# A change to a kernel

A Trainium2 kernel in raw Bass. Each change is traced through the code before it is run; then its result is given, and at the end why.

## The inputs

From the reference program:

~~~python
D_MODEL = 1024
BATCH = 1
SEQ = 256
DEPTH = 1
GRID_W = 64
CTX_LEN = 256
BLK = 128
WINDOW = 128
ROPE_BASE = 10000.0
EPS = 1e-6
NEG = -1e30
A_HEADS = 8
A_KV = 2
A_DH = 64
B_GROUPS = 4
B_DG = 64
B_CHUNK = 128
C_HEADS = 4
C_DQ = 32
C_DV = 64
D_MIX = A_HEADS * A_DH + B_GROUPS * B_DG + C_HEADS * C_DV
OFF_AQ = 0
OFF_AK = OFF_AQ + A_HEADS * A_DH
OFF_AV = OFF_AK + A_KV * A_DH
OFF_BU = OFF_AV + A_KV * A_DH
OFF_BV = OFF_BU + B_GROUPS * B_DG
OFF_CQ = OFF_BV + B_GROUPS * B_DG
OFF_CK = OFF_CQ + C_HEADS * 2 * C_DQ
OFF_CV = OFF_CK + C_HEADS * 2 * C_DQ
D_IN = OFF_CV + C_HEADS * C_DV
MOE_GROUPS = 4
MOE_PER_GROUP = 4
N_EXPERTS = MOE_GROUPS * MOE_PER_GROUP
MOE_TOPK = 2
D_EXPERT = 512
DEPTH_2 = 2
HEAD_DIM = 64
ROPE_DIM = HEAD_DIM // 4
ROPE_THETA = 500000.0
Q_BLOCK = 128
NEG_INF = -1e30
RMS_EPS = 1e-6
NSA_HEADS = 4
NSA_CMP_LEN = 32
NSA_CMP_STRIDE = 16
NSA_CMP_HIDDEN = 128
NSA_SEL_LEN = 64
NSA_SEL_TOPK = 16
NSA_WINDOW = 512
NSA_FORCE_SCORE = 1e4
FOX_HEADS = 6
def setup_inputs(seed=0):
    out = dict(first_inputs(seed))
    for name, value in second_inputs(seed + 1).items():
        if name != "x":
            out[name + "_2"] = value
    return out
def setup_inputs(seed=0):
    import zlib
    import numpy as np
    out = dict(_drawn_inputs(seed))
    spreads = {}
    factors = {'b_ada': 6.269,
     'g_mix': 8.0,
     'sink': 8.0,
     'bs_tok': 8.0,
     'g_tok': 8.0,
     'lam_q1': 64.0,
     'lam_k1': 8.0,
     'lam_q2': 8.0,
     'lam_k2': 8.0,
     'g_sub': 64.0,
     'g_ffn': 8.0,
     'b_rg': 8.0,
     'b_re': 27.483,
     'g_final': 106.017,
     'norm_g_2': 10.852,
     'nsa_cmp_pe_2': 64.0,
     'ada_b_2': 5.283,
     'nsa_cmp_w1_2': 3.788,
     'nsa_cmp_w2_2': 3.224,
     'fox_f_bias_2': 3.517}
    for name, (base, spread) in spreads.items():
        noise = np.random.default_rng([zlib.crc32(name.encode()), seed]).standard_normal(out[name].shape)
        drawn = base * np.exp(spread * noise) if base else spread * noise
        out[name] = jnp.asarray(drawn.astype(out[name].dtype))
    for name, factor in factors.items():
        out[name] = (out[name] * factor).astype(out[name].dtype)
    return out
~~~

## The kernel

This version passes the check below. Parts that the changes do not touch are left out, as marked.

~~~python
from contextlib import ExitStack
import numpy as np
import concourse.bass as bass
from concourse import mybir
F32 = mybir.dt.float32
F32R = mybir.dt.float32r
BF16 = mybir.dt.bfloat16
ACT = mybir.ActivationFunctionType
ALU = mybir.AluOpType
AX = mybir.AxisListType
P = 128
S = 256
NT = S // P
D = 1024
DC = D // P
UNIT = 2048
RING = 3
# ... lines 18 to 25 left out
MG, MPG = 4, 4
# ... lines 27 to 30 left out
LAYERS = 2
FF = 2816
FFN_GROUPS = FF // GW
NSA_H, DIL_H, FOX_H, HD = 4, 6, 6, 64
# ... lines 35 to 38 left out
QKV = 3072
C_DQ, C_DK, C_NQ, C_KS, C_KW, C_KS2, C_KC = 0, 384, 768, 1024, 1088, 1152, 1216
C_VC, C_VS, C_VW, C_FQ, C_FK, C_FV, C_DV, C_G, C_F = 1280, 1344, 1408, 1472, 1856, 2240, 2624, 3008, 3020
N_ROT = 20
T_COLS = ([C_DQ + 128 * i for i in range(3)] + [C_DK + 128 * i for i in range(3)] + [C_NQ, C_NQ + 128]
          + [C_KS, C_KW, C_KC] + [C_FQ + 128 * i for i in range(3)] + [C_FK + 128 * i for i in range(3)])
T_DQ, T_DK, T_NQ, T_SW, T_WS, T_CV, T_FQ, T_FK = 0, 3, 6, 8, 9, 10, 11, 14
T_SCALED = {0, 1, 2, 6, 7, 11, 12, 13}
NTB = len(T_COLS)
# ... lines 48 to 60 left out
    at, n = {}, 0
    for name, width in fields:
        at[name] = slice(n, n + width)
        n += width
    return at, n
S1, S1_W = columns([("c", 8), ("cc", 8), ("c2", 8), ("gmix", 8), ("gffn", 8), ("bada", 48 + 72 * LAYERS), ("wr", 160), ("br", 20),
                    ("sink", 8), ("lam", 128), ("gtok", 256), ("gsub", 64), ("ws", 512), ("bs", 4)])
S2, S2_W = columns([("pe", 32), ("w2", 192), ("ng", 24), ("fb", 6)])
K1, K1_W = columns([("id", 128), ("ones", 128), ("tri", 128), ("cosA", 64), ("sinA", 64), ("cosC", 32), ("sinC", 32),
                    ("cos2", 16), ("sin2", 16), ("code", 20), ("cmpm", 32), ("cmp01", 32), ("cmpno", 2), ("half", 2), ("eps", 2)])
class Signal:
    def __init__(self, sem, per=1):
        self.sem, self.per = sem, per
        self.up = (sem, 1)
    def at(self, k=0, layer=0):
        return self.sem, layer * self.per + (k + 1)
def bass_network(nc, W, AD, x_in, ctx_in, s1_in, s2_in, k1_in, masks_in, gf_in, out):
    with ExitStack() as ctx:
        def sb(name, shape, dt=F32):
            return ctx.enter_context(nc.sbuf_tensor(name, shape, dt))
        def sem(name):
            return ctx.enter_context(nc.semaphore(name))
        def sig(name, per=1):
            return Signal(sem(name), per)
# ... lines 85 to 90 left out
        xn = sb("xn", [P, NT, D])
        hhi = sb("hhi", [P, DC, S], F32R)
        hlo = sb("hlo", [P, DC, S], F32R)
        zr = sb("zr", [P, 2, DC, S], F32R)
        row = sb("row", [P, D])
        s1 = sb("s1", [P, S1_W])
        s2_all = sb("s2_all", [P, LAYERS, S2_W])
        s2 = sb("s2", [P, S2_W])
# ... lines 99 to 115 left out
        PS = ctx.enter_context(nc.psum_tensor("PS", [P, 8, 512], F32))
        ident, ones, tri = k1[:, K1["id"]], k1[:, K1["ones"]], k1[:, K1["tri"]]
# ... lines 118 to 138 left out
        qj = z(0, 2 * QKV).rearrange("p (t n) -> p t n", t=2)
        tb = z(6144, NTB * S).rearrange("p (b n) -> p b n", b=NTB)
        mg = z(6144, 2048).rearrange("p (t n) -> p t n", t=2)
# ... lines 142 to 148 stand in the diff
        hi_ready, lo_ready, unit_used = sem("hi_ready"), sem("lo_ready"), sem("unit_used")
        ada_landed = [sem("ada_landed0"), sem("ada_landed1")]
        ada_used, ada_used_pe = sem("ada_used"), sem("ada_used_pe")
        acc_step = sem("acc_step")
        ada_sum, ada_out, ada_rows_out, ada_cols, mod_ready = (
            sig(n) for n in ("ada_sum", "ada_out", "ada_rows_out", "ada_cols", "mod_ready"))
        small_in, mask_in, x_landed, s2_landed, gf_landed, out_landed = (
            sem(n) for n in ("small_in", "mask_in", "x_landed", "s2_landed", "gf_landed", "out_landed"))
        const_made = sig("const_made")
        silu_done, gated, h_made, hhi_done, hlo_done, y_sum = (
            sem(n) for n in ("silu_done", "gated", "h_made", "hhi_done", "hlo_done", "y_sum"))
# ... lines 160 to 165 left out
        def conv_hi(act, c, e=0):
            s = c % RING
            act.wait_ge(landed[s], e * 16 + 16 * (c // RING + 1))
            if not (isinstance(e, int) and c + 3 * e < RING):
                act.wait_ge(unit_used, e * 3 + (c - RING + 1))
            nc.scalar.activation(whi[:, s], raw[:, s], ACT.Copy).then_inc(hi_ready, 1)
        def conv_lo(dve, c, e=0):
            s = c % RING
            dve.wait_ge(hi_ready, e * 3 + (c + 1))
            nc.vector.tensor_tensor(wlo[:, s], raw[:, s], whi[:, s].bitcast(F32), ALU.subtract).then_inc(lo_ready, 1)
        def unit(pe, c, e=0):
            pe.wait_ge(lo_ready, e * 3 + (c + 1))
            return whi[:, c % RING], wlo[:, c % RING]
# ... lines 179 to 187 left out
        def half_steps(dve, v, i, e=0):
# ... lines 189 to 191 left out
            for k in range(4):
                n = 4 * i + k
                w, c, a = ada[:, i, 512 * k:512 * k + 512], cs[:, cond + n:cond + n + 1], acc[:, v % 2]
                if n == 0:
                    if vv >= 2:
                        dve.wait_ge(ada_sum.sem, e * 2 + (vv - 1))
# ... lines 198 to 205 left out
        def half_sum(pe, v, bank, e=0):
            vv = v - PE_HALVES
            pe.wait_ge(ada_used, e * 4 + (2 * vv + 2))
            if vv >= 2:
                pe.wait_ge(ada_out.sem, e * 2 + (vv - 1))
# ... lines 211 to 214 left out
        def half_out(dve, v, bank, e=0):
            dve.wait_ge(ada_sum.sem, e * 2 + (v - PE_HALVES + 1))
            b0 = S1["bada"].start
            if isinstance(e, int):
                dst = mod1[:, 4 * v:4 * v + 4] if v < B1_HALVES else mod2[:, 4 * (v - B1_HALVES):4 * (v - B1_HALVES) + 4]
                bias = s1[:, b0 + 4 * v:b0 + 4 * v + 4]
            else:
                dst = mod2[:, bass.ds(e * 8 + 4 * (v - B1_HALVES), 4)]
                bias = s1[:, bass.ds(e * 8 + (b0 + 4 * v), 4)]
            nc.vector.tensor_tensor(dst, PS[:, bank, 0:4], bias, ALU.add).then_inc(*ada_out.up)
        def mm3(out_, ah, al, bh, bl, start, stop, check=False):
# ... lines 226 to 234 stand in the diff
            return ins
        def rows_product(u, kk, xh, xl, bank, start, stop, check=False):
            wh, wl = (w.rearrange("p (k n) -> p k n", k=2)[:, kk] for w in u)
            for t in range(NT):
                for half in range(2):
                    ins = mm3(PS[:, bank + 2 * t + half], xh[:, t * P:(t + 1) * P], xl[:, t * P:(t + 1) * P],
# ... lines 241 to 250 left out
        def norm_act(act, N, k, l, src, dst):
# ... lines 252 to 255 left out
            nc.scalar.activation(dst[:, 0], src[:, 0], ACT.Copy, scale=st[:, 4:5]).then_inc(*N.xa.up)
        def norm_pool(pool, N, k, l):
# ... lines 258 to 260 left out
            nc.gpsimd.tensor_tensor(st[:, 4:6], st[:, 2:4], k1[:, K1["half"]], ALU.pow).then_inc(*N.rstd.up)
        def norm_dve(dve, N, k, l, src, dst):
            dve.wait_ge(*N.rstd.at(k, l))
            nc.vector.tensor_scalar(dst[:, 1], src[:, 1], st[:, 5:6], None, ALU.mult).then_inc(*N.xd.up)
        def turn(pe, done, src, bank, n):
            for c in range(n):
# ... lines 267 to 269 left out
                if c % 2:
                    ins.then_inc(*done.up)
# ... lines 272 to 275 left out
        def spread_act(act, N, k, l, hi, shift, bank, am_):
            act.wait_ge(*N.am.at(k, l))
            for b in range(4):
                act.wait_ge(*N.turned.at(4 * k + b, l))
                for c in range(2):
                    ins = nc.scalar.activation(hi[:, 2 * b + c], PS[:, bank + b, c * 256:(c + 1) * 256], ACT.Identity,
                                               scale=am_[:, 2 * b + c:2 * b + c + 1], bias=shift[:, 2 * b + c:2 * b + c + 1])
                ins.then_inc(*N.hi.up)
        def factors_dve(dve, N, scale, g, am_):
            nc.vector.scalar_tensor_tensor(am_[:, :], scale, 1.0, g, ALU.add, ALU.mult).then_inc(*N.am.up)
# ... lines 286 to 297 left out
        def split_act(act, turned, hi_sig, base, n, l):
            for b in range(n):
                act.wait_ge(*turned.at(base + b, l))
                nc.scalar.activation(hhi[:, 2 * b:2 * b + 2].rearrange("p c n -> p (c n)"), PS[:, b],
                                     ACT.Copy).then_inc(*hi_sig.up)
# ... lines 303 to 310 left out
        def gate_pool(pool, N, k, l):
            pool.wait_ge(*N.gcol.at(k, l))
            nc.gpsimd.tensor_tensor(diag, mid(ident, [P, DC, P]), bc(gcol[:, :], [P, DC, P]), ALU.mult).then_inc(*N.diag.up)
# ... lines 314 to 319 left out
        def gate_act(act, N, k, l):
            act.wait_ge(*N.row_mm.at(k, l))
            nc.scalar.activation(row[:, :], PS[:, 4:6].rearrange("p b n -> p (b n)"), ACT.Copy).then_inc(*N.row.up)
        def residual(dve, done, y_at):
# ... lines 324 to 330 left out
            ins.then_inc(*done.up)
        def at_gate(c0, g):
            return c0 + (3 * g - 1 if g else 0)
        def pe_gate_up(pe, g, c0, E0, h0, e=0):
            for j in range(2):
                wh, wl = (w.rearrange("p (k n) -> p k n", k=DC) for w in unit(pe, at_gate(c0, g) + j, E0 + e * 2))
# ... lines 337 to 342 left out
        def pe_down(pe, g, c, E0, h0, e=0):
# ... lines 344 to 355 left out
        def act_silu(act, g, c0, E0, h0, moe, e=0):
# ... lines 357 to 361 left out
        def act_hi(act, g, c_down, E0, h0, e=0):
# ... lines 363 to 453 left out
        IN_UNITS = [(OFF_AK, 0), (OFF_CK, 256), (OFF_CV, 512), (OFF_AQ, None), (OFF_AQ + 256, None), (OFF_CQ, None),
# ... lines 455 to 466 left out
        def bc(ap, shape):
            return ap.unsqueeze(len(shape) - 1).to_broadcast(shape)
# ... lines 469 to 480 left out
        def a_scores(p):
            t, j = (p % 16) // 8, p % 8
            if p < 16:
                r = slice(64 * (j % 2), 64 * (j % 2) + 64)
                kv = j % 2
# ... lines 486 to 495 left out
        gates = sm[:, 40:72].rearrange("p (t g j) -> p t g j", t=2, g=MG)
# ... lines 497 to 575 left out
        def pe_block1(pe):
# ... lines 577 to 596 left out
            for u in range(8):
                both = unit(pe, u)
                for src in ("c", "x"):
# ... lines 600 to 604 left out
                    xh, xl = (hhi, hlo) if src == "x" else (zhi, zlo)
# ... lines 606 to 682 left out
        def act_block1(act):
# ... lines 684 to 698 left out
            for u in range(8):
                for src in ("c", "x"):
                    if (u, src) in FILL:
                        if src == "c":
                            act.wait_ge(*proj_mm.at(u))
                            dst = pc[:, :, IN_UNITS[u][1]:IN_UNITS[u][1] + 256]
                        else:
                            act.wait_ge(unit_used, u + 1)
                            dst = pj[:, :, IN_UNITS[u][0]:IN_UNITS[u][0] + 256]
# ... lines 708 to 781 left out
            nc.gpsimd.tensor_tensor(vstat[:, 8:16], vstat[:, 0:8], k1[:, K1["half"]][:, 0:1].to_broadcast([P, 8]),
                                    ALU.pow).then_inc(*vn_scale.up)
            for t in range(NT):
                pool.wait_ge(*yc_var.at(t))
                nc.gpsimd.tensor_tensor(vstat[:, 4:8], vstat[:, 0:4], k1[:, K1["half"]][:, 0:1].to_broadcast([P, 4]),
                                        ALU.pow).then_inc(*yc_scale.up)
# ... lines 788 to 802 left out
        def dve_block1(dve):
# ... lines 804 to 817 left out
            cols = PS[:, 6, 0:32].rearrange("p (c s) -> p s c", s=2)
# ... lines 819 to 874 left out
            def finish(f):
# ... lines 876 to 904 left out
                nc.vector.tensor_scalar(vstat[:, 0:4], vstat[:, 0:4], 1.0 / C_V, EPS, ALU.mult, ALU.add).then_inc(*yc_var.up)
# ... lines 906 to 910 left out
            for i in range(PASSES + 3):
# ... lines 912 to 918 left out
                if i in (7, 15):
                    dve.drain()
                    t = i // 8
                    nc.vector.tensor_tensor(stmp[:, 8 * t:8 * t + 8], s1[:, S1["sink"]], nms[:, 8 * t:8 * t + 8],
                                            ALU.add).then_inc(*sink_sum.up)
# ... lines 924 to 946 left out
        def final_norm(dve, k, dst, done):
            dve.wait_ge(*N3.rstd.at(k))
            dve.wait_ge(gf_landed, 16 * (k + 1))
            for t in range(NT):
                ins = nc.vector.scalar_tensor_tensor(dst[:, t], xs[:, t], st[:, 4 + t:5 + t], gfin, ALU.mult, ALU.mult)
            ins.then_inc(*done.up)
# ... lines 953 to 965 stand in the diff
        ac = acc[:, :, :].rearrange("p a n -> p (a n)")
        ct, e16, hidc, kcs, vcs, m8, s8, r8, lnd, lmx, lsm = (
            ac[:, 512:768].rearrange("p (t n) -> p t n", t=2), ac[:, 128:256], ac[:, 256:288], ac[:, 320:336],
# ... lines 969 to 980 stand in the diff
                h = p % 4
                r = slice(64 * (h % 2), 64 * (h % 2) + 64)
                k = (T_SW if h % 2 == 0 else T_WS) if p < 4 else (T_WS if h % 2 == 0 else T_SW)
                return tb[r, T_NQ + h // 2], tb[r, k], 0, C_VS if p < 4 else C_VW
            h = p - 8 if p < 14 else p - 14
            r = slice(64 * (h % 2), 64 * (h % 2) + 64)
# ... lines 987 to 991 left out
        def pe_norm2(pe, k, l):
# ... lines 993 to 995 left out
            pe.wait_ge(*N2.row.at(k, l))
        def pe_layer(pe, l):
# ... lines 998 to 1001 left out
            for j in range(3):
                project(unit(pe, QK0 + j, E0), hhi, hlo, j).then_inc(unit_used, 1)
            with pe.Fori(0, 3) as i:
# ... lines 1005 to 1019 stand in the diff
            nc.tensor.matmul(PS[:, 3, 6:12], ones, lf[:, 0:6], start=True, stop=False)
            nc.tensor.matmul(PS[:, 3, 6:12], tri, lf[:, 6:12], start=False, stop=True).then_inc(*B["cum_mm"].up)
# ... lines 1022 to 1044 stand in the diff
                    o = 128 + 16 * ((h // 2) * 2 + t)
# ... lines 1046 to 1051 stand in the diff
            ins.then_inc(*B["cp_mm"].up)
            pe.wait_ge(*B["cp_out"].at(0, l))
            for i in range(8):
                ins = nc.tensor.matmul(PS[:, 7, 64 * i:64 * i + 64], pc2[:, P * i:P * i + P], vcs, start=True, stop=True)
            ins.then_inc(*B["oc_mm"].up)
            pe.wait_ge(mask_in, 32)
            pe.wait_ge(*B["fox_rows"].at(0, l))
            for i in range(PASSES2 + 2):
                if i < PASSES2:
# ... lines 1061 to 1072 left out
                if 1 <= i <= PASSES2:
# ... lines 1074 to 1077 left out
                    for n, c in enumerate((0, 256, 384)):
                        ins = nc.tensor.transpose(PS[:, 2 + p % 2, n * P:(n + 1) * P], pr2[:, p % 2, c:c + P], ident)
                    ins.then_inc(*B["p2_turned"].up)
# ... lines 1081 to 1086 stand in the diff
                    for t in range(NT):
                        for c in range(t + 1):
                            ins = nc.tensor.matmul(PS[:, bank, 64 * (slot + t):64 * (slot + t) + 64],
# ... lines 1090 to 1103 stand in the diff
            for kk in range(2):
                ins = rows_product(u, kk, hhi[:, kk], hlo[:, kk], 4, kk == 0, kk == 1)
            ins.then_inc(unit_used, 1)
            u = unit(pe, BR0 + 1, E0)
            rows_product(u, 0, hhi[:, 2], hlo[:, 2], 0, True, True).then_inc(*B["dil_mm"].up)
            pe.wait_ge(*B["br_out"].at(0, l))
            rows_product(u, 1, hhi[:, 3], hlo[:, 3], 4, True, False).then_inc(unit_used, 1)
# ... lines 1111 to 1113 left out
            ins.then_inc(unit_used, 1)
# ... lines 1115 to 1117 left out
            for w in range(4):
# ... lines 1119 to 1121 left out
                ins.then_inc(unit_used, 1)
# ... lines 1123 to 1128 left out
        def act_layer(act, l):
# ... lines 1130 to 1135 left out
            with act.Fori(0, 4) as i:
                for j in range(3):
                    act.wait_ge(unit_used, (E0 + i) * 3 + (QK0 + j + 1))
# ... lines 1139 to 1164 stand in the diff
                    if i >= 2:
                        act.wait_ge(*B["p2_turned"].at(i - 2, l))
                    for t in range(NT):
                        n = 2 * i + t
                        o = slice(256 * t, 256 * t + P * (t + 1))
# ... lines 1170 to 1195 stand in the diff
            split_act(act, B["y2_turned"], B["y2_hi"], 3, 4, l)
            for u in range(4):
                conv_hi(act, WO0 + u + RING, E0)
            act.wait_ge(*N2.x_new.at(2, l))
            act_norm2(act, 2, l)
            hidden_act(act, FFN_GROUPS, FF1, E0, l * (2 * FFN_GROUPS) + MOE_GROUPS + FFN_GROUPS, False)
        def pool_layer(pool, l):
# ... lines 1203 to 1208 stand in the diff
            norm_dve(dve, N2, k, l, xs, xn)
            spread_dve(dve, N2, k, l, hhi, hlo, modl[:, 24 * k:24 * k + 8], 0, am)
        def dve_layer(dve, l):
# ... lines 1212 to 1228 left out
            rope(dve, nc.vector, (x[:, :, :, 0:8], x[:, :, :, 8:16]), c, s_, [rt2[:, i] for i in range(4)]).then_inc(*B["rope2"].up)
            fz2 = fz.rearrange("p (t n) -> p t n", t=2)
            nc.vector.tensor_tensor(fz2, qj[:, :, C_F:C_F + 6], mid(s2[:, S2["fb"]], [P, 2, 6]), ALU.add)
            dve.drain()
# ... lines 1233 to 1260 stand in the diff
            nc.vector.tensor_copy(ct[:, :, 32:38], cum).then_inc(*B["cum_out"].up)
            dve.wait_ge(*B["cb_hi"].at(0, l))
# ... lines 1263 to 1275 stand in the diff
                                        PS[:, 6 + b, 128:192].rearrange("p (a n) -> p a n", a=2),
                                        mid(k1[:, K1["cmpm"]], [P, 2, 32]), ALU.add)
# ... lines 1278 to 1281 left out
            nc.vector.tensor_tensor(e8, e8, bc(m8, [P, 8, 16]), ALU.subtract).then_inc(*B["cs_sub"].up)
            dve.wait_ge(*B["cs_exp"].at(0, l))
            e4 = e16.rearrange("p (i n) -> p i n", i=4)
            nc.vector.tensor_tensor(e4, e4, mid(k1[:, K1["cmp01"]], [P, 4, 32]), ALU.mult).then_inc(*B["cs_done"].up)
# ... lines 1286 to 1289 left out
            nc.vector.tensor_tensor(s42, s42, mid(k1[:, K1["cmpno"]], [P, 4, 2]), ALU.add)
            dve.drain()
            nc.vector.reciprocal(r8, s8)
            dve.drain()
            gv = ge.rearrange("p (t a b k) -> p k b a t", t=2, a=2, b=2)
# ... lines 1295 to 1302 stand in the diff
                gk = ge.rearrange("p (t h k) -> p k h t", t=2, h=4)
                for b in range(2):
# ... lines 1305 to 1312 stand in the diff
                dve.drain()
                nc.vector.tensor_tensor(parts[0], parts[0], parts[1], ALU.add)
                dve.drain()
                for b in range(2):
                    nc.vector.tensor_tensor(
                        xn[:, :, 0:256].rearrange("p t (a b n) -> p b a t n", a=2, b=2)[:, b],
                        parts[0].rearrange("p (a b t n) -> p b a t n", a=2, b=2, t=2)[:, b],
                        parts[2].rearrange("p (b a t n) -> p b a t n", a=2, b=2, t=2)[:, b], ALU.add)
            for i in range(PASSES2):
                dve.wait_ge(*B["s2_mm"].at(i, l))
                nc.vector.tensor_reduce(nm2[:, 2 * i:2 * i + 2], PS[:, i % 2].rearrange("p (t n) -> p t n", t=2), AX.X, ALU.max,
# ... lines 1324 to 1329 stand in the diff
            dve.drain()
            nc.vector.tensor_reduce(lmx, lw.rearrange("p (g x) -> p x g", g=3), AX.X, ALU.max)
# ... lines 1332 to 1341 left out
            nc.vector.reciprocal(rd2[:, 28:40], den2[:, 28:40])
            dve.drain()
# ... lines 1344 to 1356 stand in the diff
                                        .unsqueeze(3).to_broadcast([P, n, 2, 64]), ALU.mult)
            dve.drain()
            nc.vector.tensor_tensor(dp[0], dp[0], dp[1], ALU.add)
# ... lines 1360 to 1376 stand in the diff
                ins.then_inc(*B["br_out"].up)
            dve.wait_ge(unit_used, E0 * 3 + (BR0 + 1))
            branch(0, 4, mg)
            conv_lo(dve, BR0 + RING, E0)
# ... lines 1381 to 1383 left out
            dve.wait_ge(unit_used, E0 * 3 + (BR0 + 3))
# ... lines 1385 to 1396 left out
        def _(sp):
            sp.dma_start(s1[:, :], s1_in).then_inc(small_in, 16)
# ... lines 1399 to 1413 left out
            sp.dma_start(gfin, gf_in[0:1, :].to_broadcast([P, D])).then_inc(gf_landed, 16)
# ... lines 1415 to 1426 left out
            sp.dma_start(gfin, gf_in[1:2, :].to_broadcast([P, D])).then_inc(gf_landed, 16)
# ... lines 1428 to 1487 left out
def wide(w):
    return w.reshape(DC, P, -1, 256).transpose(2, 1, 0, 3).reshape(-1, P, UNIT)
def tall(w):
    return w.reshape(-1, 2, P, D).transpose(0, 2, 1, 3).reshape(-1, P, UNIT)
def hidden_order(gate, up, down):
    n = len(gate)
    seq = [gate[0], up[0]]
# ... lines 1495 to 1503 left out
def kernel(**inputs):
# ... lines 1505 to 1511 left out
    seq = []
# ... lines 1513 to 1517 left out
    gate, up, down = [], [], []
# ... lines 1519 to 1524 left out
    fq = dq + 3 * 384
    kv = lambda i: np.arange(nkv + 64 * i, nkv + 64 * i + 64)
# ... lines 1527 to 1529 left out
    for l in range(LAYERS):
        ffn = []
        for f in range(2):
            w, wo = a["ffn_w_in_2"][l, f], a["ffn_w_out_2"][l, f]
            ffn.append(hidden_order(list(wide(w[:, :FF])), list(wide(w[:, FF:])), list(tall(wo))))
        m = a["mix_w_in_2"][l]
        qkv = np.zeros((D, QKV), np.float32)
# ... lines 1537 to 1543 stand in the diff
    stream = np.stack(seq)
    ada = np.concatenate([halves(a["w_ada"][0])] + [halves(a["ada_w_2"][l]) for l in range(LAYERS)])
    s1 = np.zeros((P, S1_W), np.float32)
    put = lambda name, v: s1.__setitem__((slice(None), S1[name]), v)
# ... lines 1548 to 1562 left out
    s2 = np.zeros((LAYERS, P, S2_W), np.float32)
    for l in range(LAYERS):
        s2[l][:, S2["pe"]] = a["nsa_cmp_pe_2"][l].transpose(0, 2, 1).reshape(P, 32)
        w2 = a["nsa_cmp_w2_2"][l]
# ... lines 1567 to 1579 left out
~~~

## The check

Each version is built for the chip and then run in the instruction-level simulator with its race detector on. The run must end, and the outputs must be finite and agree with the reference within bounds. A version can fail by a data race, a semaphore race, a deadlock, NaN or inf, wrong values, a read of memory that it has not written, or a refusal by the build. The simulator fills memory that was never written with NaN and refuses most reads of bytes that still belong to an earlier tile. The race detector takes semaphore waits and drains, with what follows from them, as order. Queue order serves between TensorE's matmuls and transposes, except in the row-tile case below; on another engine it does not order a compute instruction's write after an earlier compute instruction's read, whatever the distance. It also counts as data races, when nothing orders them, two engines on one PSUM bank and 32-partition quadrant, reads included; two matmuls from different row tiles of one tiling mode into one bank and quadrant; and two Pool instructions in which different Q7 cores both read or both write the same 16 partitions, the cores being counted from each operand's start partition. A wait on an engine's compute instruction covers its earlier compute instructions. Most reads of SBUF or PSUM bytes last written under another tensor's name are refused, padding included.

## Change 1, to the kernel above

~~~diff
--- before.py
+++ after.py
@@ -142,7 +142,7 @@
         a2 = ada[:, :, :].rearrange("p r n -> p (r n)")
         pr2 = a2[:, 0:1024].rearrange("p (b n) -> p b n", b=2)
         pt2 = a2[:, 1024:2048].rearrange("p (b n) -> p b n", b=2)
-        rt2 = a2[:, 2048:2048 + 4 * 2 * N_ROT * 8].rearrange("p (k t h n) -> p k t h n", k=4, t=2, h=N_ROT)
+        rt2 = xn[:, :, :].rearrange("p t n -> p (t n)")[:, 0:4 * 2 * N_ROT * 8].rearrange("p (k t h n) -> p k t h n", k=4, t=2, h=N_ROT)
         fl, fr = a2[:, 2048:2048 + 1536].rearrange("p (h n) -> p h n", h=6), a2[:, 3584:3840]
         mt2 = [a2[:, 2048 * i:2048 * i + 2048].rearrange("p (t n) -> p t n", t=2) for i in range(2)]
         landed = [sem(f"unit_landed{i}") for i in range(RING)]
@@ -226,9 +226,9 @@
             nc.tensor.matmul(out_, ah, bh, start=start, stop=False, skip_group_check=check)
             nc.tensor.matmul(out_, ah, bl, start=False, stop=False, skip_group_check=check)
             return nc.tensor.matmul(out_, al, bh, start=False, stop=stop, skip_group_check=check)
-        def project(u, xh, xl, bank):
+        def project(u, xh, xl, bank, tiles=range(NT)):
             wh, wl = (w.rearrange("p (k n) -> p k n", k=DC) for w in u)
-            for t in range(NT):
+            for t in tiles:
                 for k in range(DC):
                     ins = mm3(PS[:, bank, t * 256:(t + 1) * 256], xh[:, k, t * P:(t + 1) * P], xl[:, k, t * P:(t + 1) * P],
                               wh[:, k], wl[:, k], k == 0, k == DC - 1)
@@ -953,13 +953,13 @@
         N2 = Norm("n2", 3)
         names = {"q_out": 12, "rope2": 1, "fox_abs": 1, "fox_ln": 1, "fox_log": 1, "cum_mm": 1, "cum_out": 1, "cum_turned": 1,
                  "fox_rows": 1, "tb_mm": 17, "tb_act": 9, "tb_dve": 8, "cb_made": 1, "cb_hi": 1, "cb_lo": 1,
-                 "hid_made": 1, "ck_mm": 1, "ck_out": 1, "cs_mm": 1, "cs_sub": 1, "cs_exp": 1, "cs_done": 1, "cp_mm": 1,
+                 "hid_made": 1, "ck_mm": 1, "ck_out": 1, "cs_mm": 1, "cs_sub": 1, "zeroed": 1, "hid_turned": 1, "hid_act": 1, "oc_out": 1, "sig_done": 3, "cs_exp": 1, "cs_done": 1, "cp_mm": 1,
                  "cp_out": 1, "oc_mm": 1, "s2_mm": 20, "negmax2": 20, "exp2": 20, "p2_turned": 20, "pt2_out": 20, "pv2": 20,
                  "ya_done": 1, "den_ln": 1, "lse_sub": 1, "lse_exp": 1, "m_out": 12, "y2_turned": 7, "y2_hi": 7,
                  "y2_lo": 7, "dil_mm": 1, "br_out": 3, "y2_made": 1}
         B = {n: sig(n, per) for n, per in names.items()}
         PASSES2 = 20
-        FILL_BANK = (4, 5, 6, 7, 4)
+        FILL_BANK = (4, 5, 6, 4, 5)
         ORDER2 = list(range(11, 17)) + list(range(11))
         nm2, den2, rd2, fz, fe, lf, ge, fac = (sm[:, 0:40], sm[:, 40:80], sm[:, 80:120], sm[:, 120:132], sm[:, 132:144],
                                                sm[:, 144:156], sm[:, 156:180], sm[:, 180:256])
@@ -969,12 +969,22 @@
             ac[0:16, 336:400], ac[:, 400:408], ac[:, 408:416], ac[:, 416:424], ac[:, 424:436], ac[:, 436:440], ac[:, 440:444])
         w8 = [ac[:, 448 + 8 * i:456 + 8 * i] for i in range(3)]
         lw = ac[:, 480:492]
-        cb = a2[:, 1024:1536]
-        cb_hi, cb_lo = (zr[:, i, 0:2].rearrange("p c n -> p (c n)") for i in range(2))
-        pc2 = qj[0:16, 0, 0:1024]
+        cb = a2[:, 1024:2048]
+        cb_hi, cb_lo = (zr[:, i, 0:4].rearrange("p c n -> p (c n)") for i in range(2))
+        hidt = ac[0:32, 768:896]
+        pc2 = row[0:16, :]
+        oc_part = ac[:, 512:1024]
+        tbf = tb.rearrange("p b n -> p (b n)")
+        nsa_part = [tbf[:, 6 * S:8 * S], tbf[:, 8 * S:10 * S]]
+        dil_part = [tbf[:, b * S:b * S + S] for b in (2, 3, 4)]
+        G = [qj[:, :, 256 * f:256 * f + 256] for f in range(5)] + [qj[:, :, C_FQ + 256 * f:C_FQ + 256 * f + 256] for f in range(3)]
+        G += [row[:, 512 * f:512 * f + 512].rearrange("p (t n) -> p t n", t=2) for f in range(2)]
+        G += [xn[:, :, 640:896], s1[:, S1["ws"]].rearrange("p (t n) -> p t n", t=2)]
+        ATT_GATES = {3 * (h // 2) + h % 2: (5 + h // 2, h % 2) for h in range(14)}
         FF0, QK0 = LAYER0, LAYER0 + FFN_UNITS
-        CM0 = QK0 + 12
-        BR0 = CM0 + 14
+        CM0 = QK0 + 15
+        BR0 = QK0 + 26
+        CG = [QK0 + 12 + f + (2 if f >= 3 else 0) for f in range(12)]
         WO0, FF1 = BR0 + 3, QK0 + MIX_UNITS
         def pass2(p):
             if p < 8:
@@ -1005,15 +1015,22 @@
                 for j in range(3):
                     pe.wait_ge(B["q_out"].sem, l * 12 + i * 3 + (j + 1))
                     project(unit(pe, QK0 + 3 + j, E0 + i), hhi, hlo, j).then_inc(unit_used, 1)
+            def gate_unit(f, bank, tile=None):
+                ins = project(unit(pe, CG[f], E0), hhi, hlo, bank, range(NT) if tile is None else (tile,))
+                if tile != 0:
+                    ins.then_inc(unit_used, 1)
+            gate_unit(0, 4)
             pe.wait_ge(*B["q_out"].at(11, l))
             for i, b in enumerate(ORDER2):
                 if i == 6:
+                    gate_unit(1, 5)
                     pe.wait_ge(*B["rope2"].at(0, l))
                 if i >= 4:
                     pe.wait_ge(*(B["tb_act"] if i % 2 == 0 else B["tb_dve"]).at(i // 2 - 2, l))
                 for t in range(NT):
                     ins = nc.tensor.transpose(PS[:, i % 4, t * P:(t + 1) * P], qj[:, t, T_COLS[b]:T_COLS[b] + P], ident)
                 ins.then_inc(*B["tb_mm"].up)
+            gate_unit(2, 6)
             pe.wait_ge(*B["tb_dve"].at(7, l))
             pe.wait_ge(*B["fox_log"].at(0, l))
             nc.tensor.matmul(PS[:, 3, 0:6], tri, lf[:, 0:6], start=True, stop=True)
@@ -1022,23 +1039,28 @@
             pe.wait_ge(*B["cb_lo"].at(0, l))
             for u in range(2):
                 wh, wl = (w.rearrange("p (t n) -> p t n", t=16) for w in unit(pe, CM0 + u, E0))
-                for kv in range(2):
-                    r = slice(64 * kv, 64 * kv + 64)
-                    for t in range(16):
-                        c = slice((16 * u + t) * 16, (16 * u + t) * 16 + 16)
-                        ins = mm3(PS[:, 6 + kv, 0:16], wh[r, t], wl[r, t], cb_hi[r, c], cb_lo[r, c], u + t == 0, u + t == 16,
-                                  True)
+                for t in range(16):
+                    c = slice((16 * u + t) * 32, (16 * u + t) * 32 + 32)
+                    ins = mm3(PS[0:32, 7, 0:P], cb_hi[:, c], cb_lo[:, c], wh[:, t], wl[:, t], u + t == 0, u + t == 16)
                 ins.then_inc(unit_used, 1)
+            pe.wait_ge(*B["m_out"].at(0, l))
+            gate_unit(3, 4, 0)
             pe.wait_ge(*B["cum_out"].at(0, l))
             for t in range(NT):
                 ins = nc.tensor.transpose(PS[:, 3, (1 + t) * P:(2 + t) * P], ct[:, t], ident)
             ins.then_inc(*B["cum_turned"].up)
+            pe.wait_ge(*B["tb_act"].at(8, l))
+            pe.wait_ge(*B["hid_act"].at(0, l))
+            nc.tensor.transpose(PS[:, 2, 0:32], hidt, ident[0:32, 0:32]).then_inc(*B["hid_turned"].up)
+            gate_unit(3, 4, 1)
             pe.wait_ge(*B["hid_made"].at(0, l))
             w2 = s2[:, S2["w2"]]
-            nc.tensor.matmul(PS[:, 6, 64:80], w2[:, 0:128], hidc[:, 0:16], start=True, stop=True)
-            nc.tensor.matmul(PS[0:16, 7, 64:128], hidc[:, 16:32], w2[:, 128:192], start=True, stop=True).then_inc(*B["ck_mm"].up)
+            nc.tensor.matmul(PS[:, 1, 0:16], w2[:, 0:128], hidc[:, 0:16], start=True, stop=True)
+            nc.tensor.matmul(PS[0:16, 0, 0:64], hidc[:, 16:32], w2[:, 128:192], start=True, stop=True).then_inc(*B["ck_mm"].up)
+            pe.wait_ge(*B["m_out"].at(1, l))
+            gate_unit(4, 5, 0)
             pe.wait_ge(*B["ck_out"].at(0, l))
-            pe.wait_ge(*B["tb_act"].at(8, l))
+            pe.wait_ge(*B["m_out"].at(2, l))
             for h in range(NSA_H):
                 r = slice(64 * (h % 2), 64 * (h % 2) + 64)
                 for t in range(NT):
@@ -1046,6 +1068,7 @@
                     ins = nc.tensor.matmul(PS[:, 6 + h % 2, o:o + 16], tb[r, T_NQ + h // 2, t * P:(t + 1) * P], kcs[r, :],
                                            start=True, stop=True)
             ins.then_inc(*B["cs_mm"].up)
+            gate_unit(4, 5, 1)
             pe.wait_ge(*B["cs_done"].at(0, l))
             for i in range(8):
                 ins = nc.tensor.transpose(PS[0:16, 6 + i // 4, (i % 4) * P:(i % 4 + 1) * P], e16[:, 16 * i:16 * i + 16], ident)
@@ -1081,6 +1104,8 @@
                 if i >= 2:
                     p = i - 2
                     pe.wait_ge(*B["pt2_out"].at(p, l))
+                    if p in (0, 4):
+                        pe.wait_ge(*B["m_out"].at(3 + p // 4, l))
                     if p == 12:
                         pe.wait_ge(*B["ya_done"].at(0, l))
                     bank, slot, v = FILL_BANK[p // 4], (p % 4) * 2, pass2(p)[3]
@@ -1090,14 +1115,12 @@
                                                    pt2[:, p % 2, (t + c) * P:(t + c + 1) * P], qj[:, c, v:v + 64],
                                                    start=c == 0, stop=c == t)
                     ins.then_inc(*B["pv2"].up)
+                if i in ATT_GATES:
+                    f, tile = ATT_GATES[i]
+                    if tile == 0:
+                        pe.wait_ge(*(B["oc_out"].at(0, l) if f == 5 else B["m_out"].at(f - 1, l)))
+                    gate_unit(f, 7, tile)
             pe.wait_ge(*B["y2_made"].at(0, l))
-            for j in range(3):
-                project(unit(pe, CM0 + 2 + j, E0), hhi, hlo, j).then_inc(unit_used, 1)
-            with pe.Fori(0, 3) as i:
-                for j in range(3):
-                    pe.wait_ge(B["m_out"].sem, l * 12 + i * 3 + (j + 1))
-                    project(unit(pe, CM0 + 5 + j, E0 + i), hhi, hlo, j).then_inc(unit_used, 1)
-            pe.wait_ge(*B["m_out"].at(11, l))
             turn(pe, B["y2_turned"], xn, 0, 6)
             pe.wait_ge(*B["y2_lo"].at(2, l))
             u = unit(pe, BR0, E0)
@@ -1139,26 +1162,42 @@
                     nc.scalar.activation(qj[:, :, bass.ds(i * 768 + j * 256, 256)], PS[:, j].rearrange("p (t n) -> p t n", t=2),
                                          ACT.Copy).then_inc(*B["q_out"].up)
                     conv_hi(act, QK0 + j + RING, E0 + i)
+            def gate_out(f, bank, conv=True):
+                act.wait_ge(unit_used, E0 * 3 + (CG[f] + 1))
+                nc.scalar.activation(G[f], PS[:, bank].rearrange("p (t n) -> p t n", t=2), ACT.Copy).then_inc(*B["m_out"].up)
+                if conv:
+                    conv_hi(act, CG[f] + RING, E0)
             act.wait_ge(*B["fox_abs"].at(0, l))
             nc.scalar.activation(ge.rearrange("p (t n) -> p t n", t=2), qj[:, :, C_G:C_F], ACT.Exp, scale=-1.0)
             nc.scalar.activation(fe, fe, ACT.Exp, scale=-1.0)
             act.drain()
             nc.scalar.activation(fe, fe, ACT.Ln, bias=1.0).then_inc(*B["fox_ln"].up)
-            for i in range(0, NTB, 2):
-                act.wait_ge(*B["tb_mm"].at(i, l))
-                b = ORDER2[i]
-                nc.scalar.activation(tb[:, b], PS[:, i % 4, 0:256], ACT.Copy,
-                                     scale=HD ** -0.5 if b in T_SCALED else 1.0).then_inc(*B["tb_act"].up)
+            def turned_out(a, b):
+                for i in range(a, b, 2):
+                    act.wait_ge(*B["tb_mm"].at(i, l))
+                    k = ORDER2[i]
+                    nc.scalar.activation(tb[:, k], PS[:, i % 4, 0:256], ACT.Copy,
+                                         scale=HD ** -0.5 if k in T_SCALED else 1.0).then_inc(*B["tb_act"].up)
+            conv_hi(act, CG[0] + RING, E0)
+            turned_out(0, 6)
+            conv_hi(act, CG[1] + RING, E0)
+            turned_out(6, NTB)
+            for f in range(2):
+                gate_out(f, 4 + f, False)
+            gate_out(2, 6)
             act.wait_ge(*B["cb_made"].at(0, l))
             nc.scalar.activation(cb_hi, cb, ACT.Copy).then_inc(*B["cb_hi"].up)
             conv_hi(act, CM0 + RING, E0)
             conv_hi(act, CM0 + 1 + RING, E0)
             act.wait_ge(unit_used, E0 * 3 + (CM0 + 2))
-            nc.scalar.activation(hidc.rearrange("p (b n) -> p b n", b=2), PS[:, 6:8, 0:16], ACT.Silu).then_inc(*B["hid_made"].up)
+            nc.scalar.activation(hidt, PS[0:32, 7, 0:P], ACT.Silu).then_inc(*B["hid_act"].up)
+            gate_out(3, 4)
             act.wait_ge(*B["cs_sub"].at(0, l))
             nc.scalar.activation(e16, e16, ACT.Exp).then_inc(*B["cs_exp"].up)
+            gate_out(4, 5, False)
             act.wait_ge(*B["cp_mm"].at(0, l))
             nc.scalar.activation(pc2, PS[0:16, 6:8].rearrange("p b n -> p (b n)"), ACT.Copy).then_inc(*B["cp_out"].up)
+            conv_hi(act, CG[4] + RING, E0)
             for i in range(PASSES2 + 1):
                 if i < PASSES2:
                     act.wait_ge(*B["negmax2"].at(i, l))
@@ -1170,26 +1209,24 @@
                         ins = nc.scalar.activation(pr2[:, i % 2, o], PS[:, i % 2, o], ACT.Exp, bias=nm2[:, n:n + 1],
                                                    accum_out=den2[:, n:n + 1])
                     ins.then_inc(*B["exp2"].up)
+                done = ATT_GATES.get(i - 1, (0, 0))
+                if done[1]:
+                    gate_out(done[0], 7, False)
                 if i >= 1:
                     p = i - 1
                     act.wait_ge(*B["p2_turned"].at(p, l))
                     if p >= 2:
                         act.wait_ge(*B["pv2"].at(p - 2, l))
                     nc.scalar.activation(pt2[:, p % 2, 0:384], PS[:, 2 + p % 2, 0:384], ACT.Copy).then_inc(*B["pt2_out"].up)
+                if done[1]:
+                    conv_hi(act, CG[done[0]] + RING, E0)
             nc.scalar.activation(lnd, den2[:, 16:28], ACT.Ln).then_inc(*B["den_ln"].up)
             act.wait_ge(*B["lse_sub"].at(0, l))
             nc.scalar.activation(lw, lw, ACT.Exp).then_inc(*B["lse_exp"].up)
-            def gate_columns(c, f, e, col):
-                act.wait_ge(unit_used, (E0 + e) * 3 + (c + 1))
-                nc.scalar.activation(qj[:, :, col], PS[:, f % 3].rearrange("p (t n) -> p t n", t=2),
-                                     ACT.Sigmoid).then_inc(*B["m_out"].up)
-                conv_hi(act, c + RING, E0 + e)
-            gate_columns(CM0 + 2, 0, 0, slice(0, 256))
-            with act.Fori(0, 3) as i:
-                for j in range(3):
-                    gate_columns(CM0 + 3 + j, 1 + j, i, bass.ds(i * 768 + (j + 1) * 256, 256))
-            for j in range(2):
-                gate_columns(CM0 + 12 + j, 10 + j, 0, slice((10 + j) * 256, (11 + j) * 256))
+            for b in range(3):
+                for f in range(4 * b, 4 * b + 4):
+                    ins = nc.scalar.activation(G[f], G[f], ACT.Sigmoid)
+                ins.then_inc(*B["sig_done"].up)
             split_act(act, B["y2_turned"], B["y2_hi"], 0, 3, l)
             for u in range(3):
                 conv_hi(act, BR0 + u + RING, E0)
@@ -1203,6 +1240,11 @@
             for k in range(3):
                 norm_pool(pool, N2, k, l)
                 gate_pool(pool, N2, k, l)
+                if k == 1:
+                    nc.gpsimd.memset(cb, 0.0)
+                    nc.gpsimd.memset(fl, 0.0)
+                    nc.gpsimd.memset(ct, 0.0)
+                    nc.gpsimd.memset(fr, 1.0).then_inc(*B["zeroed"].up)
         def dve_norm2(dve, k, l):
             factors_dve(dve, N2, modl[:, 24 * k + 8:24 * k + 16], s2[:, S2["ng"]][:, 8 * k:8 * k + 8], am)
             gate_dve(dve, N2, modl[:, 24 * k + 16:24 * k + 24], 1.0 if k == 1 else 0.5)
@@ -1233,28 +1275,33 @@
             nc.vector.tensor_scalar(fe, fz, -1.0, None, ALU.mult)
             dve.drain()
             nc.vector.tensor_tensor(fe, fe, fz, ALU.max).then_inc(*B["fox_abs"].up)
-            nc.vector.memset(fl, 0.0)
-            nc.vector.memset(fr, 1.0)
-            nc.vector.memset(ct, 0.0)
-            nc.vector.memset(cb.rearrange("p (t n) -> p t n", n=16)[:, :, 15:16], 0.0)
+            dve.wait_ge(*B["zeroed"].at(0, l))
             dve.wait_ge(*B["fox_ln"].at(0, l))
             nc.vector.scalar_tensor_tensor(lf, fz, 0.0, fe, ALU.min, ALU.subtract).then_inc(*B["fox_log"].up)
             nc.vector.tensor_scalar(ge, ge, 1.0, None, ALU.add)
             dve.drain()
             nc.vector.reciprocal(ge, ge)
             nc.vector.tensor_copy(fl[0:6], bc(ident[0:6, 0:6], [6, 6, 256]))
-            for i in range(1, NTB, 2):
-                dve.wait_ge(*B["tb_mm"].at(i, l))
-                b = ORDER2[i]
-                nc.vector.tensor_scalar(tb[:, b], PS[:, i % 4, 0:256], HD ** -0.5 if b in T_SCALED else 1.0, None,
-                                        ALU.mult).then_inc(*B["tb_dve"].up)
+            conv_lo(dve, CG[0] + RING, E0)
+            def turned_out(a, b):
+                for i in range(a, b, 2):
+                    dve.wait_ge(*B["tb_mm"].at(i, l))
+                    k = ORDER2[i]
+                    nc.vector.tensor_scalar(tb[:, k], PS[:, i % 4, 0:256], HD ** -0.5 if k in T_SCALED else 1.0, None,
+                                            ALU.mult).then_inc(*B["tb_dve"].up)
+            turned_out(1, 7)
+            conv_lo(dve, CG[1] + RING, E0)
+            turned_out(7, NTB)
             dve.wait_ge(*B["tb_act"].at(8, l))
-            cb3 = cb.rearrange("p (t n) -> p t n", n=16)
+            cb3 = cb.rearrange("p (t n) -> p t n", n=32)
             kcv = tb[:, T_CV].rearrange("p (n t) -> p t n", t=16)
-            for half in range(2):
-                ins = nc.vector.tensor_tensor(cb3[:, 16 * half:16 * half + 16, 0:15], kcv[:, :, half:half + 15],
-                                              bc(s2[:, S2["pe"]][:, 16 * half:16 * half + 16], [P, 16, 15]), ALU.add)
+            for kv in range(2):
+                r = slice(64 * kv, 64 * kv + 64)
+                for half in range(2):
+                    ins = nc.vector.tensor_tensor(cb3[r, 16 * half:16 * half + 16, 16 * kv:16 * kv + 15], kcv[r, :, half:half + 15],
+                                                  bc(s2[r, S2["pe"]][:, 16 * half:16 * half + 16], [64, 16, 15]), ALU.add)
             ins.then_inc(*B["cb_made"].up)
+            conv_lo(dve, CG[2] + RING, E0)
             dve.wait_ge(*B["cum_mm"].at(0, l))
             cum = PS[:, 3, 0:12].rearrange("p (t n) -> p t n", t=2)
             nc.vector.tensor_scalar(ct[:, :, 0:6], cum, -1.0, None, ALU.mult)
@@ -1263,13 +1310,16 @@
             nc.vector.tensor_tensor(cb_lo, cb, cb_hi.bitcast(F32), ALU.subtract).then_inc(*B["cb_lo"].up)
             conv_lo(dve, CM0 + RING, E0)
             conv_lo(dve, CM0 + 1 + RING, E0)
+            dve.wait_ge(*B["hid_turned"].at(0, l))
+            nc.vector.tensor_copy(hidc, PS[:, 2, 0:32]).then_inc(*B["hid_made"].up)
             dve.wait_ge(*B["cum_turned"].at(0, l))
             nc.vector.tensor_copy(fr[0:6], PS[0:6, 3, 128:384])
             nc.vector.tensor_tensor(fl[32:38], mid(PS[32:38, 3, 128:384], [6, 6, 256]), bc(ident[32:38, 32:38], [6, 6, 256]),
                                     ALU.mult).then_inc(*B["fox_rows"].up)
             dve.wait_ge(*B["ck_mm"].at(0, l))
-            nc.vector.tensor_copy(kcs, PS[:, 6, 64:80])
-            nc.vector.tensor_copy(vcs, PS[0:16, 7, 64:128]).then_inc(*B["ck_out"].up)
+            nc.vector.tensor_copy(kcs, PS[:, 1, 0:16])
+            nc.vector.tensor_copy(vcs, PS[0:16, 0, 0:64]).then_inc(*B["ck_out"].up)
+            conv_lo(dve, CG[3] + RING, E0)
             dve.wait_ge(*B["cs_mm"].at(0, l))
             for b in range(2):
                 nc.vector.tensor_tensor(e16[:, 64 * b:64 * b + 64].rearrange("p (a n) -> p a n", a=2),
@@ -1295,8 +1345,12 @@
             w3 = w8[2].rearrange("p (b a t) -> p b a t", b=2, a=2)
             r83 = r8.rearrange("p (b a t) -> p b a t", b=2, a=2)
             nc.vector.tensor_tensor(w3, r83, gv[:, 0], ALU.mult)
+            conv_lo(dve, CG[4] + RING, E0)
+            dve.drain()
+            dve.wait_ge(*B["oc_mm"].at(0, l))
+            nc.vector.tensor_tensor(oc_part.rearrange("p (i n) -> p i n", i=8), PS[:, 7].rearrange("p (i n) -> p i n", i=8),
+                                    bc(w8[2], [P, 8, 64]), ALU.mult).then_inc(*B["oc_out"].up)
             def nsa_out():
-                dve.wait_ge(*B["oc_mm"].at(0, l))
                 dve.wait_ge(*B["pv2"].at(7, l))
                 nc.vector.reciprocal(rd2[:, 0:16], den2[:, 0:16])
                 dve.drain()
@@ -1305,8 +1359,8 @@
                     nc.vector.tensor_tensor(w8[b].rearrange("p (h t) -> p h t", t=2),
                                             rd2[:, 8 * b:8 * b + 8].rearrange("p (h t) -> p h t", t=2), gk[:, 1 + b], ALU.mult)
                 dve.drain()
-                parts = [qj[:, 1, 0:512], qj[:, 1, 512:1024], qj[:, 0, 0:512]]
-                for b, bank in enumerate((4, 5, 7)):
+                parts = nsa_part + [oc_part]
+                for b, bank in enumerate((4, 5)):
                     ins = nc.vector.tensor_tensor(parts[b].rearrange("p (i n) -> p i n", i=8),
                                                   PS[:, bank].rearrange("p (i n) -> p i n", i=8), bc(w8[b], [P, 8, 64]), ALU.mult)
                 ins.then_inc(*B["ya_done"].up)
@@ -1324,6 +1378,10 @@
                                         negate=True).then_inc(*B["negmax2"].up)
                 if i == 12:
                     nsa_out()
+                done = ATT_GATES.get(i - 1, (0, 0))
+                if done[1]:
+                    conv_lo(dve, CG[done[0]] + RING, E0)
+            conv_lo(dve, CG[11] + RING, E0)
             dve.wait_ge(*B["den_ln"].at(0, l))
             lw3 = lw.rearrange("p (g x) -> p g x", g=3)
             nc.vector.tensor_tensor(lw, lnd, nm2[:, 16:28], ALU.subtract)
@@ -1344,13 +1402,13 @@
             nc.vector.tensor_tensor(f12, f12, lw, ALU.mult)
             dve.drain()
             dve.wait_ge(*B["pv2"].at(19, l))
-            dp = [qj[:, 1, 256 * i:256 * i + 256] for i in range(3)]
+            dp = dil_part
             for g in range(3):
-                bank, o = (6, 256 * g) if g < 2 else (7, 0)
+                bank, o = (6, 256 * g) if g < 2 else (4, 0)
                 nc.vector.tensor_tensor(dp[g].rearrange("p (x n) -> p x n", x=4),
                                         PS[:, bank, o:o + 256].rearrange("p (x n) -> p x n", x=4),
                                         bc(f12[:, 4 * g:4 * g + 4], [P, 4, 64]), ALU.mult)
-            for h0_, n, bank, o in ((0, 2, 7, 256), (2, 4, 4, 0)):
+            for h0_, n, bank, o in ((0, 2, 4, 256), (2, 4, 5, 0)):
                 nc.vector.tensor_tensor(y_slot(384 + 64 * h0_, n),
                                         PS[:, bank, o:o + 128 * n].rearrange("p (h t n) -> p h t n", h=n, t=2),
                                         rd2[:, 28 + 2 * h0_:28 + 2 * h0_ + 2 * n].rearrange("p (h t) -> p h t", t=2)
@@ -1360,17 +1418,13 @@
             dve.drain()
             nc.vector.tensor_tensor(y_slot(256, 2), dp[0].rearrange("p (h t n) -> p h t n", h=2, t=2),
                                     dp[2].rearrange("p (h t n) -> p h t n", h=2, t=2), ALU.add).then_inc(*B["y2_made"].up)
-            conv_lo(dve, CM0 + 2 + RING, E0)
-            with dve.Fori(0, 3) as i:
-                for j in range(3):
-                    conv_lo(dve, CM0 + 3 + j + RING, E0 + i)
-            for j in range(2):
-                conv_lo(dve, CM0 + 12 + j + RING, E0)
             split_dve(dve, B["y2_hi"], B["y2_lo"], 0, 3, l)
             def branch(b, bank, dst):
-                for t in range(NT):
-                    ins = nc.vector.tensor_tensor(dst[:, t], PS[:, bank + 2 * t:bank + 2 * t + 2].rearrange("p b n -> p (b n)"),
-                                                  qj[:, t, D * b:D * b + D], ALU.mult)
+                dve.wait_ge(*B["sig_done"].at(b, l))
+                for j in range(4):
+                    cols = slice(256 * (j % 2), 256 * (j % 2) + 256)
+                    ins = nc.vector.tensor_tensor(dst[:, :, 256 * j:256 * j + 256], PS[:, bank + j // 2:bank + 4:2, cols],
+                                                  G[4 * b + j], ALU.mult)
                 if b:
                     dve.drain()
                     ins = nc.vector.tensor_tensor(mg, mg, dst, ALU.add)
@@ -1537,7 +1591,8 @@
         qkv[:, :len(order)] = m[:, order]
         w1 = a["nsa_cmp_w1_2"][l].reshape(2, 32, 64, 128).transpose(0, 2, 1, 3).reshape(P, 32 * 128)
         branches = np.concatenate([a["br_w_nsa_2"][l], a["br_w_dil_2"][l], a["br_w_fox_2"][l]])
-        seq += ffn[0] + list(wide(qkv)) + [w1[:, :UNIT], w1[:, UNIT:]] + list(wide(m[:, fq + 1158:]))
+        gates = list(wide(m[:, fq + 1158:]))
+        seq += ffn[0] + list(wide(qkv)) + gates[:3] + [w1[:, :UNIT], w1[:, UNIT:]] + gates[3:]
         seq += list(tall(branches)) + list(tall(a["mix_w_out_2"][l])) + ffn[1]
     seq += [np.zeros((P, UNIT), np.float32)] * RING
     assert len(seq) == N_UNITS
~~~

### Trace

1. Inventory, in diff order.
- `rt2` moves from `a2` to `xn`, flat 0:1280. `project` gains `tiles`.
- New signals `zeroed`, `hid_turned`, `hid_act`, `oc_out`, `sig_done`; `FILL_BANK` becomes (4,5,6,4,5).
- `cb` doubles to `a2[:,1024:2048]`, `cb_hi`/`cb_lo` double; new `hidt`, `pc2` in `row`, `oc_part` in `acc`, `nsa_part`/`dil_part` in `tb`. Gate stores `G` lie in `qj`, `row`, `xn[:, :, 640:896]` and `s1` "ws".
- PE: gate projections move before and into attention; the compression product becomes [32,128] in bank 7 plus a transpose in bank 2.
- ACT: `gate_out` copies, later in-place sigmoids.
- Pool: four memsets. DVE: moved `conv_lo`, early `oc_part`, new `branch`.
- Host: three gates go ahead of `w1`.

2. Unit order. The host gives gates 0-2, two `w1`, gates 3-11. `CG` is QK0+12,13,14, then QK0+17..25; `CM0` is QK0+15; `BR0` is QK0+26. That is 12+3+2+9 = 26, in agreement.

3. Do the conversions stay sequential? ACT issues CG0+3 = QK0+15, CG1+3 = 16, gate_out(2) 17, CM0+3 = 18, 19, gate_out(3) 20, CG4+3 = 21, then CG5..CG11 give 22..28. DVE issues CG0, CG1, CG2 (15, 16, 17), CM0's two (18, 19), CG3 (20), CG4 (21), loop CG5..CG10, then `CG[11]` after the loop, since i-1 = 19 would need i = 20 and the DVE loop ends at 19. ACT's loop reaches 20. Both lists run 15..28.

4. Deadlock in the loop? `ATT_GATES` keys are 0,1,3,4,6,7,9,10,12,13,15,16,18,19 for f = 5..11. At i=3 PE waits m_out(5), which ACT issues in trip 2 after exp2(2); exp2(2) needs negmax2(2), already fed by PE's trip-2 scores. At i=18 it waits m_out(10), from ACT trip 17. DVE's `conv_lo` in trip 2 follows negmax2(2) and needs ACT's conv after p2_turned(1), which PE issues in trip 2. The visible cycle is open.

5. PSUM banks. Gates 0,1,2 use 4,5,6. Gate 3 tile 0 waits m_out(0) for bank 4, gate 4 waits m_out(1) for bank 5, and the cs product waits m_out(2) for bank 6. Attention's banks 4 and 5 wait m_out(3) and m_out(4) at p=0 and 4. Bank 7 goes from the [32,128] product (hid_act) to cs, cp, oc, then gate 5 after oc_out. Passes 12-15 take bank 4 again after ya_done; bank 6 at pass 8 has cp_out behind it. Bank 2 for `hidt` follows tb_act(8); banks 1 and 0 follow tb_dve(7) and tb_act(8). The split tiles keep complete groups: tile 1's starting flag follows tile 0's last add, so cleared bits hurt nothing (the Trainium skill, PSUM, says only bits are cleared, not data).

6. Compression layout. `cb` column t*32 + 16*kv + n is nonzero only on partitions 64kv..64kv+63, so contraction over 128 rows gives row 16kv+n for that kv alone. Pool's zeroes supply the other half; DVE waits `zeroed` first. The transpose yields [128,32], hidden columns 0:16 and 16:32 as the later products read them.

7. New stores in `acc`, `row`, `qj`. `oc_part` covers `ct` and `hidt`. DVE passed cum_turned and hid_turned before writing it, so both PE reads are finished. `pc2` is read by oc_mm before gate 8 enters `row`. G[0..4] occupy `qj` 0:1280, with V columns starting at 1280; ACT has waited tb_mm 16, covering all transposes. G[5..7] occupy 1472:2240, ending at C_FV. No live V column is covered.

8. `rt2` in `xn`: the projection already consumed the normalised form from hhi/hlo, and the rope work precedes y writes on DVE. No live value is seen there.

9. Is `xn[:, :, 640:896]` free for G[10]? The y layout follows from printed lines: NSA writes `xn[:, :, 0:256]`; dilated goes to `y_slot(256, 2)`, 128 columns; fox goes to `y_slot(384 + 64 * h0_, n)` with (0,2) and (2,4), i.e. 384:512 and 512:768. `turn(pe, B["y2_turned"], xn, 0, 6)` turns six 128-column blocks of `xn`, 0:768. The definition of `y_slot` is left out, but the six-block turn of `xn` independently makes 640:768 the last fox block. G[10] overlaps it by 128 columns in each token tile.

10. Orders on that overlap. ACT writes G[10] in trip 17. Next it runs den_ln, waits lse_sub, issues lse_exp, then `nc.scalar.activation(G[f], G[f], ACT.Sigmoid)` with f=10 in the third group. ACT waits on nothing between lse_exp and that sigmoid. DVE needs lse_exp for its weights and then writes the fox y after pv2(19); it increments y2_made. The sigmoids do not wait y2_made. DVE waits sig_done only inside `branch`, after y2_made and after the split. So the DVE write of 512:768 and ACT's read/write of 640:896 have no edge either way.

11. PE side: its turn waits y2_made, a DVE event, and reads block 5 of `xn`. ACT's G[10] sigmoid is not an antecedent of y2_made either, since only lse_exp is. Thus PE reading 640:768 and ACT rewriting it are unordered as well. Values suffer too: either y or gate 10 is lost in those columns.

12. Remaining: `branch` reads `PS[:, bank + j // 2:bank + 4:2, cols]`, giving banks b+j//2 and b+2+j//2 for the two token tiles, matching `rows_product`'s bank + 2t + half. G[11] in "ws" overwrites a first-block constant; its later readers are not printed, so nothing is claimed.

13. Forecast: the unit ring, bank handoffs and zeroing appear consistent. The fault expected first is the ACT sigmoid on G[10] against DVE's fox output and PE's transpose of `xn` 640:768. The missing edge exists on every schedule, so the race detector should report it before the wrong values reach the comparison.

Verdict before the run: it fails with a data race (chance of passing: 4 in 100).

### Result

The version failed with a data race.

~~~text
RaceCondition: Single-core race (core 0)
WRITE(xn) without proper synchronization with prior op WRITE(xn) which is Activation instruction #542, but this WRITE is only synchronized with Activation instructions through #531.
Prior Instruction I-6080 : ACT Activation out=[dt.float32@xn_set+640:[[2048, 128], [1024, 2], [1, 256]]] in=[dt.float32@xn_set+640:[[2048, 128], [1024, 2], [1, 256]], 0, 1, 0] func=ActivationFunctionType.Sigmoid 
Current Instruction I-7599 : DVE TensorTensor out=[dt.float32@xn_set+512:[[2048, 128], [64, 4], [1024, 2], [1, 64]]] in=[dt.float32@PS_set+2560:[[4096, 128], [1, 512]], dt.float32@sm_set+112:[[256, 128], [1, 8], [0, 64]]] op=AluOpType.mult 
~~~

## Trying a fix

Steps 9 and 10 found it: Activation #542 is G[10]'s sigmoid at xn_set+640, and the DVE write at xn_set+512 is fox y. G[10] needs a store clear of y. `pc2`, G[8] and G[9] likely repeat the slip, overwriting the gate that `gate_act` leaves in `row`.

~~~diff
--- before.py
+++ after.py
@@ -973,5 +973,5 @@
         cb_hi, cb_lo = (zr[:, i, 0:4].rearrange("p c n -> p (c n)") for i in range(2))
         hidt = ac[0:32, 768:896]
-        pc2 = row[0:16, :]
+        pc2 = xn[0:16, 0, :]
         oc_part = ac[:, 512:1024]
         tbf = tb.rearrange("p b n -> p (b n)")
@@ -979,6 +979,6 @@
         dil_part = [tbf[:, b * S:b * S + S] for b in (2, 3, 4)]
         G = [qj[:, :, 256 * f:256 * f + 256] for f in range(5)] + [qj[:, :, C_FQ + 256 * f:C_FQ + 256 * f + 256] for f in range(3)]
-        G += [row[:, 512 * f:512 * f + 512].rearrange("p (t n) -> p t n", t=2) for f in range(2)]
-        G += [xn[:, :, 640:896], s1[:, S1["ws"]].rearrange("p (t n) -> p t n", t=2)]
+        G += [xn[:, :, 768:1024], nsa_part[1].rearrange("p (t n) -> p t n", t=2)]
+        G += [oc_part.rearrange("p (t n) -> p t n", t=2), s1[:, S1["ws"]].rearrange("p (t n) -> p t n", t=2)]
         ATT_GATES = {3 * (h // 2) + h % 2: (5 + h // 2, h % 2) for h in range(14)}
         FF0, QK0 = LAYER0, LAYER0 + FFN_UNITS
~~~

G[8] takes xn columns 768:1024, beyond y. G[9] and G[10] enter tb blocks 8 and 9 and `oc_part` in ACT trips 14 and 17, whose negmax2 waits follow `nsa_out`. `pc2` in `xn` is dead once oc_mm is waited, and mg ends at tb block 7. `row` keeps its gate. The risks are a left-out user of `xn` or `acc` before the last branch, a reader of "ws", and a second fault hidden so far. Chance of passing: 72 in 100.

The patched version passed the check.

The run confirms that the patched stores hold together under the check; it was not run on a chip. Moving G[10] out of `xn` 640:896 cures the reported overlap and adds no wait. Moving `pc2`, G[8] and G[9] out of `row` rests on a guess at the left-out `residual`, and no run tested it alone. Nothing of the change is given up. For the reported pair, `xn[:, :, 768:1024]` for G[10] was another place.

## Why change 1 failed

The deciding rule is the check's: accesses of two engines to the same bytes, at least one of them a write, must be ordered by waits, directly or through a chain. Before the change the gates went to `qj` and were projected only after `y2_made`, so no gate touched `xn`.

A chip would be harmed: the code has two live values in one place. The fox write always destroys raw or sigmoided gate columns, and a sigmoid arriving later also damages y before or during the PE transpose (not run).

The trace in hindsight. Steps 9 and 10 decided it, with the true pair and the true missing edge.

Two statements are false. Step 10, "ACT writes G[10] in trip 17. Next it runs den_ln": ACT first runs trips 18 to 20, including the copy of gate 11. Step 11, "either y or gate 10 is lost": gate 10 loses columns 640:768 in every order, since its copy precedes the fox write; y may be lost as well.

Step 9 inferred the y layout without the left-out `y_slot`; the message bears it out. Step 12's doubt about "ws" is answered as far as the check goes: the patched version keeps G[11] there and passed. Step 7 gave no account of other uses of `row`; the runs do not show whether they mattered, since the first stopped at `xn` and the patched version leaves `row` to the gate.

To carry over. When a change parks values in spare columns of a live buffer, compare the column ranges with every later writer and reader over the value's whole life, including in-place rewrites, and find the wait that orders each overlapping pair. Where both values are still needed, a wait alone is no cure, since the later write still destroys the earlier value: one of them needs another place.
